# A model block: two gated FFNs around a recurrent and attention mixer

A Trainium2 kernel in raw Bass, and a series of changes to it. Each change is traced through the code, then its result is given.

The kernel takes 256 tokens of width 1024 through a gated FFN, a mixer with low-rank branches, a second FFN and a final norm. The Sync engine loads weight chunks of 256 columns into two slots of `raw`; the Scalar engine copies each to `whi`, the Vector engine puts the remainder in `wlo`, and `three` issues three matmuls per product. In each FFN, eleven groups pass through `silu` and `prod` into `hid_hi` and `hid_lo`, which the down projection reads before `add_down` adds its result into `x`. The engines run separate streams, ordered only by counting semaphores such as `lo_ready`, `multiplied`, `hid_prod` and `x_ffn_odd`. SBUF tensors come from nested scopes, so the mixer's buffers reuse bytes that the FFN scope has given back.

## The inputs

The reference program's inputs, by name, type and shape:

~~~text
x: float32 [1, 256, 1024]
rel_bias: float32 [32, 8]
norm_ffn1: float32 [1, 1024]
ffn1_gate: float32 [1, 1024, 2816]
ffn1_up: float32 [1, 1024, 2816]
ffn1_down: float32 [1, 2816, 1024]
norm_mix: float32 [1, 1024]
w_in: float32 [1, 1024, 5120]
mix_rkv: float32 [1, 3, 512]
mix_wag: float32 [1, 3, 1024]
w_lora_a: float32 [1, 1024, 64]
w_lora_b: float32 [1, 64, 512]
w0: float32 [1, 512]
a_lora_a: float32 [1, 1024, 64]
a_lora_b: float32 [1, 64, 512]
a0: float32 [1, 512]
g_lora_a: float32 [1, 1024, 160]
g_lora_b: float32 [1, 160, 512]
k_k: float32 [1, 512]
k_a: float32 [1, 512]
r_k: float32 [1, 8, 64]
ln_x_w: float32 [1, 512]
ln_x_b: float32 [1, 512]
proj_a: float32 [1, 512, 1024]
proj_b: float32 [1, 512, 1024]
w_out: float32 [1, 1024, 1024]
norm_ffn2: float32 [1, 1024]
ffn2_gate: float32 [1, 1024, 2816]
ffn2_up: float32 [1, 1024, 2816]
ffn2_down: float32 [1, 2816, 1024]
norm_final: float32 [1024]
~~~

## The kernel

This version passes the check below. Parts that the changes do not touch are left out, as marked.

~~~python
from contextlib import ExitStack
from types import SimpleNamespace
import concourse.bass as bass
from concourse import mybir
import numpy as np
F32 = mybir.dt.float32
F32R = mybir.dt.float32r
ALU = mybir.AluOpType
ACT = mybir.ActivationFunctionType
P = 128
T = 256
D = 1024
KD = D // P
FF = 2816
FT = FF // P
W = 256
H = 8
HD = 64
WM = H * HD
HT = WM // P
C = 64
NCH = T // C
DL, AL, GL = 64, 64, 160
NB, MAXD = 32, 1024
RMS_EPS = 1e-6
GN_EPS = HD * 1e-5
NEG = -1e30
KS = (8, 8, 6)
NDOWN = len(KS) * D // W
EXP_HALF = float(np.exp(-0.5))
N_FFN1 = 0
N_DOWN1 = N_FFN1 + 2 * FF // W
N_RKV = N_DOWN1 + NDOWN
N_QK = N_RKV + 3 * WM // W
N_V = N_QK + 2 * WM // W
N_GATE = N_V + WM // W
N_PROJ = N_GATE + 2 * D // W
N_OUT = N_PROJ + D // W
N_FFN2 = N_OUT + D // W
N_DOWN2 = N_FFN2 + 2 * FF // W
N_ALL = N_DOWN2 + NDOWN
VECS = {}
# ... lines 43 to 46 left out
NVEC = sum(c for _, c in VECS.values())
CONSTS = ("ident", "flip", "mean_d", "head_sum", "head_mean", "low_a", "low_r", "g2", "lev2", "lev4",
          "lev8", "lev16", "lev32")
CCOL = {name: i * P for i, name in enumerate(CONSTS)}
C_SUI, C_EPS = len(CONSTS) * P, len(CONSTS) * P + HD
C_HOT = C_EPS + 2
C_NEG = C_HOT + 384
C_ALL = C_NEG + 384
def shape_constants():
# ... lines 56 to 79 left out
    c[:H, C_NEG:C_NEG + 384] = np.where(dist < 0, NEG, 0.0)[None, :]
    return c
SIGNALS = """
x_in vec_in const_in vecT x_T x_loaded vec_ready
hi_ready lo_ready multiplied
squares mean_sq rms_ready rstd_ready h_ready hhi_ready hlo_ready
silu_done hid_prod hid_hi hid_lo down_first x_ffn_even x_ffn_odd
bias_row bias_row_sb bias_out bias_in bias_flip bias_ready
lora_in pads_zero h_diff xw_ready xa_ready xg_ready
mix_taken
tw_done ta_done tg_done tw_ready ta_ready tg_ready
# ... lines 91 to 102 left out
def trunk(nc, A, consts, out):
    bias_dram = nc.dram_tensor("bias_rows", (H, 384), F32, kind="Internal").ap()
    with ExitStack() as ctx:
        def sb(name, shape, dt=F32, scope=ctx):
            return scope.enter_context(nc.sbuf_tensor(name, shape, dt))
        sg = SimpleNamespace(**{n: ctx.enter_context(nc.semaphore(n)) for n in SIGNALS})
        w_landed = [ctx.enter_context(nc.semaphore(f"w_landed{i}")) for i in range(2)]
        bank = [ctx.enter_context(nc.psum_tensor(f"bank{i}", [P, 512], F32)) for i in range(8)]
        raw = [sb(f"w_raw{i}", [P, KD, W]) for i in range(2)]
        whi = [sb(f"w_hi{i}", [P, KD, W], F32R) for i in range(2)]
        wlo = [sb(f"w_lo{i}", [P, KD, W], F32R) for i in range(2)]
        x = sb("x", [P, KD, T])
        cst = sb("cst", [P, C_ALL])
        vec = sb("vec", [P, NVEC])
        rms = sb("rms", [P, T])
        rstd = sb("rstd", [P, T])
        bias_sb = sb("bias_sb", [H, 384])
        def mat(name):
            return cst[:, CCOL[name]:CCOL[name] + P]
        ident, flip = mat("ident"), mat("flip")
        def v(name, i):
            return vec[:, VECS[name][0] + i:VECS[name][0] + i + 1]
        with ExitStack() as sc:
            x_tok = sb("x_tok", [P, 2, D], scope=sc)
            vec_rows = sb("vec_rows", [NVEC, P], scope=sc)
            rel = sb("rel", [NB, H], scope=sc)
        with ExitStack() as sc:
            h_f = sb("h_f", [P, KD, T], scope=sc)
            hhi_f = sb("hhi_f", [P, KD, T], F32R, scope=sc)
            hlo_f = sb("hlo_f", [P, KD, T], F32R, scope=sc)
            silu = sb("silu", [P, 2, T], scope=sc)
            prod = sb("prod", [P, 2, T], scope=sc)
            hid_hi = sb("hid_hi_t", [P, FT, T], F32R, scope=sc)
            hid_lo = sb("hid_lo_t", [P, FT, T], F32R, scope=sc)
            out_tok = sb("out_tok", [P, 2, D], scope=sc)
        with ExitStack() as mix:
            def mb(name, shape, dt=F32, scope=mix):
                return sb(name, shape, dt, scope)
            r = mb("r", [P, HT, T])
            k = mb("k", [P, HT, T])
# ... lines 143 to 149 left out
            AR = mb("AR", [P, 2, HT, T])
# ... lines 151 to 163 left out
            with ExitStack() as sc:
                h_m = mb("h_m", [P, KD, T + 1], scope=sc)
                hhi_m = mb("hhi_m", [P, KD, T], F32R, scope=sc)
                hlo_m = mb("hlo_m", [P, KD, T], F32R, scope=sc)
                rkv = mb("rkv", [P, 3 * HT, T + 1], scope=sc)
                tws = mb("tws", [DL, T], scope=sc)
                tas = mb("tas", [AL, T], scope=sc)
                tg0 = mb("tg0", [P, T], scope=sc)
                tg1 = mb("tg1", [GL - P, T], scope=sc)
                with ExitStack() as sc2:
                    laB = mb("laB", [AL, 2 * WM], scope=sc2)[:, 0:WM]
                    lgA = mb("lgA", [P, KD, GL], scope=sc2)
                flat = aa[:].rearrange("p j t -> p (j t)")
                lwA = flat[:, 0:KD * DL].rearrange("p (c n) -> p c n", c=KD)
                laA = flat[:, KD * DL:2 * KD * DL].rearrange("p (c n) -> p c n", c=KD)
                lwB = run[:].rearrange("p a b -> p (a b)")[0:DL, 0:WM]
                flat = gg[:].rearrange("p j t -> p (j t)")
                lgB0, lgB1 = flat[:, 0:WM], flat[0:GL - P, WM:2 * WM]
                qk = mb("qk", [P, 2 * HT, T], scope=sc)
                va = mb("va", [P, 2, WM], scope=sc)
            with ExitStack() as sc:
                bias_w = mb("bias_w", [P, H, T], scope=sc)
                bias = mb("bias", [P, H, T], scope=sc)
# ... lines 187 to 189 left out
            with ExitStack() as sc:
                vt = mb("vt", [P, 2, WM], scope=sc)
                bct = mb("bct", [P, 2, WM], scope=sc)
                kct = mb("kct", [P, 2, WM], scope=sc)
                NR = mb("NR", [P, H, 2, P], scope=sc)
                KK = mb("KK", [P, H, 2, P], scope=sc)
                G = mb("G", [P, H, P], scope=sc)
                TT = mb("TT", [P, H, P], scope=sc)
                IU = mb("IU", [P, H, P], scope=sc)
                phi = mb("phi", [P, 2, 2, HT, C], scope=sc)
                state = mb("state", [P, NCH, HT, C], scope=sc)
                AX = mb("AX", [P, 2, H, P], scope=sc)
                AS = IU
            with ExitStack() as sc:
                ybhi = mb("ybhi", [P, HT, T], F32R, scope=sc)
                yblo = mb("yblo", [P, HT, T], F32R, scope=sc)
# ... lines 206 to 220 left out
        FFN = ((0, N_FFN1, N_DOWN1), (1, N_FFN2, N_DOWN2))
        NG = FF // W
        block = ctx.enter_context(nc.Block())
        @block.sync
        def _(sp):
            def load(n, half, slot, src, kts=KD, first=0):
                if not isinstance(n, int) or n >= 2:
                    sp.wait_ge(sg.lo_ready, n - 1)
                sp.dma_start(raw[slot][:, first:first + kts], src).then_inc(w_landed[slot], 16)
            sp.dma_start(x_tok[:], A["x"][0].rearrange("(j p) d -> p j d", p=P)).then_inc(sg.x_in, 16)
            sp.dma_start(cst[:], consts).then_inc(sg.const_in, 16)
            for f, base, down in FFN:
                load(base, base // 2, 0, gate_w[f][:, :, 0:W])
                load(base + 1, base // 2, 1, up_w[f][:, :, 0:W])
                with sp.Fori(1, NG) as i:
                    load(2 * i + base, None, 0, gate_w[f][:, :, bass.ts(i, W)])
                    load(2 * i + base + 1, None, 1, up_w[f][:, :, bass.ts(i, W)])
                with sp.Fori(0, D // W // 2) as jp:
                    for t in range(6):
                        k0 = sum(KS[:t % 3])
                        load(6 * jp + (down + t), None, t % 2,
                             down_w[f][:, k0:k0 + KS[t % 3], bass.ds(jp * (2 * W) + (t // 3) * W, W)], KS[t % 3])
                if f == 0:
                    with sp.Fori(0, 3 * WM // W // 2) as i:
                        for s in range(2):
                            load(2 * i + N_RKV + s, None, s,
                                 w_in[:, :, bass.ds(i * (2 * W) + (3 * WM + s * W), W)])
                    with sp.Fori(0, 3 * WM // W // 2) as i:
                        for s in range(2):
                            load(2 * i + N_QK + s, None, s, w_in[:, :, bass.ds(i * (2 * W) + s * W, W)])
                    with sp.Fori(0, 2 * D // W // 2) as i:
                        for s in range(2):
                            load(2 * i + N_GATE + s, None, s,
                                 w_in[:, :, bass.ds(i * (2 * W) + (6 * WM + s * W), W)])
                    with sp.Fori(0, D // W // 2) as i:
                        for s in range(2):
                            cols = bass.ds(i * (2 * W) + s * W, W)
                            sp.wait_ge(sg.lo_ready, 2 * i + N_PROJ + s - 1)
                            sp.dma_start(raw[s][:, 0:HT], proj_w[0][:, :, cols]).then_inc(w_landed[s], 16)
                            sp.dma_start(raw[s][:, HT:2 * HT], proj_w[1][:, :, cols]).then_inc(w_landed[s], 16)
                    with sp.Fori(0, D // W // 2) as i:
                        for s in range(2):
                            load(2 * i + N_OUT + s, None, s, w_out[:, :, bass.ds(i * (2 * W) + s * W, W)])
# ... lines 264 to 267 left out
        def landings(n):
            return n // 2 + 1 + max(0, min(n // 2, N_OUT // 2 - 1) - N_PROJ // 2 + 1)
        EXTRA2 = landings(N_FFN2) - (N_FFN2 // 2 + 1)
        @block.gpsimd
        def _(pool):
            row = 0
            for name, (at, cols) in VECS.items():
                src = A[name]
                flat = {1: "d -> d", 2: "l d -> (l d)", 3: "l a d -> (l a d)"}[len(src.shape)]
                src = (src if len(src.shape) == 1 else src.rearrange(flat)).rearrange("(c p) -> c p", p=P)
                pool.dma_start(vec_rows[at:at + cols, :], src).then_inc(sg.vec_in, 16)
            pool.dma_start(rel[:], A["rel_bias"]).then_inc(sg.vec_in, 16)
            pool.wait_ge(sg.bias_row_sb, 1)
            pool.dma_start(bias_dram, bias_sb[:]).then_inc(sg.bias_out, 16)
            pool.wait_ge(sg.bias_out, 16)
            pool.wait_ge(sg.x_ffn_odd, KD // 2)
            for t, name in ((lwA, "w_lora_a"), (laA, "a_lora_a"), (lgA[:], "g_lora_a")):
                pool.dma_start(t, A[name][0].rearrange("(c p) n -> p c n", p=P)).then_inc(sg.lora_in, 16)
            for t, name in ((lwB, "w_lora_b"), (laB, "a_lora_b")):
                pool.dma_start(t, A[name][0]).then_inc(sg.lora_in, 16)
            pool.dma_start(lgB0, A["g_lora_b"][0][0:P]).then_inc(sg.lora_in, 16)
            pool.dma_start(lgB1, A["g_lora_b"][0][P:GL]).then_inc(sg.lora_in, 16)
            nc.gpsimd.memset(one[:], 0.0).then_inc(sg.pads_zero, 1)
            nc.gpsimd.memset(dec[:, :, 0:1], 0.0).then_inc(sg.pads_zero, 1)
            nc.gpsimd.memset(rkv[:, :, 0:1], 0.0).then_inc(sg.pads_zero, 1)
            pool.wait_ge(sg.pads_zero, 3)
            nc.gpsimd.memset(one[:, :, 0:1], 1.0).then_inc(sg.pads_zero, 1)
            pool.wait_ge(sg.h_ready, 2 * KD)
            nc.gpsimd.tensor_tensor(diff, h_m[:, :, 0:T], h_m[:, :, 1:T + 1], ALU.subtract).then_inc(sg.h_diff, 1)
            pool.wait_ge(sg.h_diff, 1)
            def mixed(which, dst, signal):
                for c in range(KD):
                    nc.gpsimd.tensor_scalar(dst[:, c], diff[:, c], v("mix_wag", which * KD + c), None,
                                            ALU.mult).then_inc(signal, 1)
                pool.wait_ge(signal, KD)
                nc.gpsimd.tensor_tensor(dst, dst, h_m[:, :, 1:T + 1], ALU.add).then_inc(signal, 1)
            mixed(0, xa0, sg.xw_ready)
            mixed(1, xa1, sg.xa_ready)
            pool.wait_ge(sg.tw_done, 1)
            mixed(2, xa0, sg.xg_ready)
            pool.wait_ge(sg.multiplied, N_PROJ)
            pool.wait_ge(sg.xg_ready, KD + 1)
            pool.dma_start(bias_w[:], bass.AP(bias_dram.tensor, 0, [[1, P], [384, H], [1, T]])).then_inc(sg.bias_in, 16)
        @block.scalar
        def _(act):
            def hi(n, half, slot, kts=KD):
                act.wait_ge(w_landed[slot], 16 * half)
                if not isinstance(n, int) or n >= 2:
                    act.wait_ge(sg.multiplied, n - 1)
                nc.scalar.activation(whi[slot][:, 0:kts], raw[slot][:, 0:kts], ACT.Copy).then_inc(sg.hi_ready, 1)
            def hi_at(n, kts=KD):
                hi(n, landings(n), n % 2, kts)
            def norm(q, h, hview, split=None):
                for j in range(4):
                    nc.scalar.activation(hview[:, 2 * j:2 * j + 2], x[:, 2 * j:2 * j + 2],
                                         ACT.Square).then_inc(sg.squares, 1)
                act.wait_ge(sg.mean_sq, q + 1)
                nc.scalar.activation(rms[:], bank[4][:, 0:T], ACT.Sqrt,
                                     bias=cst[:, C_EPS:C_EPS + 1]).then_inc(sg.rms_ready, 1)
                if split is not None:
                    for j in range(4):
                        act.wait_ge(sg.h_ready, q * KD + 2 * j + 2)
                        nc.scalar.activation(split[:, 2 * j:2 * j + 2], hview[:, 2 * j:2 * j + 2],
                                             ACT.Copy).then_inc(sg.hhi_ready, 1)
            def ffn(f, base, down):
                extra = EXTRA2 if f else 0
                g0 = NG * f
                def body(i, nexts):
                    act.wait_ge(sg.multiplied, i * 2 + (base + 1))
                    act.wait_ge(sg.hid_prod, i + g0)
                    nc.scalar.activation(silu[:], bank[0][:], ACT.Silu).then_inc(sg.silu_done, 1)
                    nexts[0]()
                    nexts[1]()
                    act.wait_ge(sg.hid_prod, i + (g0 + 1))
                    nc.scalar.activation(hid_hi[:, bass.ds(i * 2, 2)], prod[:], ACT.Copy).then_inc(sg.hid_hi, 1)
                with act.Fori(0, NG - 1) as i:
                    body(i, [lambda s=s: hi(2 * i + (base + 2 + s), i + (base // 2 + 2 + extra), s)
                             for s in range(2)])
                body(NG - 1, [lambda s=s: hi(down + s, down // 2 + 1 + extra, s) for s in range(2)])
                def down_pair(jp, steps):
                    for t in range(2, 2 + steps):
                        hi(6 * jp + (down + t), 3 * jp + (down // 2 + t // 2 + 1 + extra), t % 2, KS[t % 3])
                if f == 0:
                    with act.Fori(0, 2) as jp:
                        down_pair(jp, 6)
                else:
                    down_pair(0, 6)
                    down_pair(1, 4)
            act.wait_ge(sg.vecT, 1)
            nc.scalar.activation(vec[:], bank[7][:, 0:NVEC], ACT.Copy).then_inc(sg.vec_ready, 1)
            for q in range(4):
                act.wait_ge(sg.x_T, q + 1)
                nc.scalar.activation(x[:, 2 * q:2 * q + 2], bank[q][:].rearrange("p (c t) -> p c t", c=2),
                                     ACT.Copy).then_inc(sg.x_loaded, 1)
            act.wait_ge(sg.x_loaded, 4)
            norm(0, h_f, h_f, hhi_f)
            hi_at(0)
            hi_at(1)
            ffn(0, N_FFN1, N_DOWN1)
            act.wait_ge(sg.x_ffn_odd, KD // 2)
            norm(1, h_m, h_m[:, :, 1:T + 1], hhi_m)
            def take(c, slot, dst, func=ACT.Copy, scale=1.0):
                act.wait_ge(sg.multiplied, N_RKV + c + 1)
                nc.scalar.activation(dst, bank[slot][:].rearrange("p (m t) -> p m t", m=2), func,
                                     scale=scale).then_inc(sg.mix_taken, 1)
            n = N_RKV
            act.wait_ge(sg.pads_zero, 4)
            for c in range(6):
                take(c, c % 2, rkv[:, 2 * c:2 * c + 2, 1:T + 1])
# ... lines 377 to 379 left out
            act.wait_ge(sg.ta_done, 1)
            nc.scalar.activation(tas[:], bank[3][0:AL, 0:T], ACT.Copy).then_inc(sg.ta_ready, 1)
            act.wait_ge(sg.z_done, 1)
            for j in range(HT):
# ... lines 384 to 392 left out
            for c in range(6, 20):
# ... lines 394 to 405 left out
                if c == 8:
                    act.wait_ge(sg.tg_done, 1)
                    nc.scalar.activation(tg0[:], bank[4][:, 0:T], ACT.Sigmoid).then_inc(sg.tg_ready, 1)
                    nc.scalar.activation(tg1[:], bank[5][0:GL - P, 0:T], ACT.Sigmoid).then_inc(sg.tg_ready, 1)
                if c == 9:
                    act.wait_ge(sg.kk_ss, 1)
# ... lines 412 to 477 left out
            for c in range(4):
                act.wait_ge(sg.merged, c + 1)
                nc.scalar.activation(mhi[:, 2 * c:2 * c + 2], mg[:, 2 * c:2 * c + 2], ACT.Copy).then_inc(sg.m_hi, 1)
                hi_at(N_PROJ + c + 2)
            for c in range(4):
                hi_at(N_OUT + c + 2)
            act.wait_ge(sg.x_mix, 4)
            norm(2, h_f, h_f, hhi_f)
            ffn(1, N_FFN2, N_DOWN2)
            act.wait_ge(sg.x_ffn_odd, KD)
            norm(3, h_f, h_f)
            for q in (1, 3):
                act.wait_ge(sg.final_T, q + 1)
                nc.scalar.activation(out_tok[:, q // 2, (q % 2) * 512:(q % 2 + 1) * 512], bank[q][:],
                                     ACT.Copy).then_inc(sg.final_copied_act, 1)
        @block.vector
        def _(dve):
            chain = [0]
            def link(ins):
                chain[0] += 1
                ins.then_inc(sg.dve_chain, 1)
                dve.wait_ge(sg.dve_chain, chain[0])
            def lo(n, slot, kts=KD):
                dve.wait_ge(sg.hi_ready, n + 1)
                nc.vector.tensor_tensor(wlo[slot][:, 0:kts], raw[slot][:, 0:kts],
                                        whi[slot][:, 0:kts].bitcast(F32), ALU.subtract).then_inc(sg.lo_ready, 1)
            def norm(q, gain, hview, split=None):
                dve.wait_ge(sg.rms_ready, q + 1)
                link(nc.vector.reciprocal(rstd[:], rms[:]))
                for c in range(KD):
                    nc.vector.scalar_tensor_tensor(out=hview[:, c], in0=x[:, c], scalar=v(gain, c), in1=rstd[:],
                                                   op0=ALU.mult, op1=ALU.mult).then_inc(sg.h_ready, 1)
                if split is not None:
                    for j in range(4):
                        dve.wait_ge(sg.hhi_ready, 4 * q + j + 1)
                        nc.vector.tensor_tensor(split[1][:, 2 * j:2 * j + 2], hview[:, 2 * j:2 * j + 2],
                                                split[0][:, 2 * j:2 * j + 2].bitcast(F32),
                                                ALU.subtract).then_inc(sg.hlo_ready, 1)
            def ffn(f, base, down):
                g0 = NG * f
                def body(i, nexts):
                    nexts[0]()
                    dve.wait_ge(sg.multiplied, i * 2 + (base + 2))
                    dve.wait_ge(sg.silu_done, i + (g0 + 1))
                    dve.wait_ge(sg.hid_lo, i + g0)
                    nc.vector.tensor_tensor(prod[:], silu[:], bank[1][:].rearrange("p (m t) -> p m t", m=2),
                                            ALU.mult).then_inc(sg.hid_prod, 1)
                    nexts[1]()
                    dve.wait_ge(sg.hid_hi, i + (g0 + 1))
                    nc.vector.tensor_tensor(hid_lo[:, bass.ds(i * 2, 2)], prod[:],
                                            hid_hi[:, bass.ds(i * 2, 2)].bitcast(F32),
                                            ALU.subtract).then_inc(sg.hid_lo, 1)
                with dve.Fori(0, NG - 1) as i:
                    body(i, [lambda s=s: lo(2 * i + (base + 2 + s), s) for s in range(2)])
                body(NG - 1, [lambda s=s: lo(down + s, s) for s in range(2)])
                def add_down(jp, half, m):
                    if m == 0:
                        dve.wait_ge(sg.down_first, 2 * jp + (half + f * (D // W) + 1))
                    else:
                        dve.wait_ge(sg.multiplied, 6 * jp + (down + 3 * half + 3))
                    xt = x[:, bass.ds(4 * jp + (2 * half + m), 1)].rearrange("p a t -> p (a t)")
                    nc.vector.scalar_tensor_tensor(out=xt, in0=bank[2 + m][:, 0:T], scalar=0.5, in1=xt,
                                                   op0=ALU.mult, op1=ALU.add)\
                        .then_inc((sg.x_ffn_even, sg.x_ffn_odd)[m], 1)
                def down_pair(jp, steps):
                    for t in range(6):
                        if t < steps:
                            lo(6 * jp + (down + t + 2), t % 2, KS[(t + 2) % 3])
                        if t % 3 == 1:
                            add_down(jp, t // 3, 0)
                            add_down(jp, t // 3, 1)
                if f == 0:
                    with dve.Fori(0, 2) as jp:
                        down_pair(jp, 6)
                else:
                    down_pair(0, 6)
                    down_pair(1, 4)
            dve.wait_ge(sg.bias_row, 1)
            nc.vector.tensor_tensor(bias_sb[:], bank[6][0:H, 0:384], cst[0:H, C_NEG:C_NEG + 384],
                                    ALU.add).then_inc(sg.bias_row_sb, 1)
            dve.wait_ge(sg.vec_ready, 1)
            norm(0, "norm_ffn1", h_f, (hhi_f, hlo_f))
            lo(0, 0)
            lo(1, 1)
            ffn(0, N_FFN1, N_DOWN1)
            dve.wait_ge(sg.x_ffn_odd, KD // 2)
            link(nc.vector.memset(h_m[:, :, 0:1], 0.0))
            norm(1, "norm_mix", h_m[:, :, 1:T + 1], (hhi_m, hlo_m))
            def shift_mix(which, dst, chunk):
                dve.wait_ge(sg.mix_taken, chunk)
                src = rkv[:, which * HT:(which + 1) * HT]
                link(nc.vector.tensor_tensor(kt[:], src[:, :, 0:T], src[:, :, 1:T + 1], ALU.subtract))
                for j in range(HT):
                    last = nc.vector.scalar_tensor_tensor(out=dst[:, j], in0=kt[:, j], scalar=v("mix_rkv", which * HT + j),
                                                          in1=src[:, j, 1:T + 1], op0=ALU.mult, op1=ALU.add)
                link(last)
            view = lambda t: t[:].rearrange("p j (q c) -> p (j q) c", c=C)
            bank2 = lambda i: bank[i][:].rearrange("p (m t) -> p m t", m=2)
            for c in range(20):
                lo(N_RKV + c + 2, c % 2)
                if c == 1:
                    shift_mix(0, r, 2)
# ... lines 580 to 673 left out
            for J in range(2):
                def mask(name, n):
                    return mat(name).unsqueeze(1).to_broadcast([P, n, P])
                for q in range(8):
                    dve.wait_ge(sg.pair_done, 8 * J + q + 1)
# ... lines 679 to 748 left out
            for c in range(4):
# ... lines 750 to 757 left out
                nc.vector.tensor_tensor(mlo[:, 2 * c:2 * c + 2], mg[:, 2 * c:2 * c + 2],
                                        mhi[:, 2 * c:2 * c + 2].bitcast(F32), ALU.subtract).then_inc(sg.m_lo, 1)
                lo(N_PROJ + c + 2, c % 2)
            for c in range(4):
                lo(N_OUT + c + 2, c % 2)
                dve.wait_ge(sg.multiplied, N_OUT + c + 1)
                nc.vector.tensor_tensor(x[:, 2 * c:2 * c + 2], x[:, 2 * c:2 * c + 2], bank2(4 + c % 2),
                                        ALU.add).then_inc(sg.x_mix, 1)
            dve.wait_ge(sg.x_mix, 4)
            norm(2, "norm_ffn2", h_f, (hhi_f, hlo_f))
            ffn(1, N_FFN2, N_DOWN2)
            dve.wait_ge(sg.x_ffn_odd, KD)
            norm(3, "norm_final", h_f)
            for q in (0, 2):
                dve.wait_ge(sg.final_T, q + 1)
                nc.vector.tensor_copy(out_tok[:, q // 2, (q % 2) * 512:(q % 2 + 1) * 512], bank[q][:])\
                    .then_inc(sg.final_copied, 1)
        @block.tensor
        def _(pe):
            mm = nc.tensor.matmul
            def part(dst, lhsT, rhs, start=False):
                return mm(dst, lhsT, rhs, start=start, stop=True, skip_group_check=True)
            def three(dst, slot, k_, cols, xh, xl, start, stop):
                mm(dst, whi[slot][:, k_, cols], xl, start=start, stop=False)
                mm(dst, wlo[slot][:, k_, cols], xh, start=False, stop=False)
                return mm(dst, whi[slot][:, k_, cols], xh, start=False, stop=stop)
            def columns(dst, slot, hh, hl, q=None, ks=range(KD)):
                for m in range(2):
                    for c in ks:
                        if q is not None and m == 0 and c % 2 == 0:
                            pe.wait_ge(sg.hlo_ready, 4 * q + c // 2 + 1)
                        last = three(dst[:, m * T:(m + 1) * T], slot, c, slice(m * P, (m + 1) * P),
                                     hh[:, c], hl[:, c], c == ks[0], c == ks[-1])
                return last
            def norm(q, hview):
                for c in range(KD):
                    if c % 2 == 0:
                        pe.wait_ge(sg.squares, 4 * q + c // 2 + 1)
                    last = mm(bank[4][:, 0:T], mat("mean_d"), hview[:, c], start=c == 0, stop=c == KD - 1)
                last.then_inc(sg.mean_sq, 1)
            def ffn(f, base, down, q):
                g0 = NG * f
                def chunk(i, s, q_=None):
                    pe.wait_ge(sg.lo_ready, 2 * i + (base + 1 + s))
                    pe.wait_ge((sg.silu_done, sg.hid_prod)[s], i + g0)
                    columns(bank[s], s, hhi_f, hlo_f, q_).then_inc(sg.multiplied, 1)
                chunk(0, 0, q)
                chunk(0, 1)
                with pe.Fori(1, NG) as i:
                    chunk(i, 0)
                    chunk(i, 1)
                with pe.Fori(0, D // W // 2) as jp:
                    for t in range(6):
                        part_, s, half = t % 3, t % 2, t // 3
                        k0 = sum(KS[:part_])
                        pe.wait_ge(sg.lo_ready, 6 * jp + (down + t + 1))
                        pe.wait_ge(sg.hid_lo, g0 + (k0 + KS[part_]) // 2)
                        for m in range(2):
                            if part_ == 0:
                                pe.wait_ge((sg.x_ffn_even, sg.x_ffn_odd)[m], 2 * jp + (f * (D // W) + half))
                            for c in range(KS[part_]):
                                last = three(bank[2 + m][:, 0:T], s, c, slice(m * P, (m + 1) * P),
                                             hid_hi[:, k0 + c], hid_lo[:, k0 + c],
                                             k0 + c == 0, k0 + c == FT - 1)
                            if part_ == 2 and m == 0:
                                last.then_inc(sg.down_first, 1)
                        last.then_inc(sg.multiplied, 1)
            pe.wait_ge(sg.const_in, 16)
            pe.wait_ge(sg.x_in, 16)
# ... lines 827 to 839 left out
            def product(c, s, q=None):
                pe.wait_ge(sg.lo_ready, N_RKV + c + 1)
                if not isinstance(c, int) or c >= 2:
                    pe.wait_ge(sg.mix_taken, c - 1)
                columns(bank[s], s, hhi_m, hlo_m, q).then_inc(sg.multiplied, 1)
            product(0, 0, 1)
            product(1, 1)
            with pe.Fori(2, 6, 2) as c:
                product(c, 0)
                product(c + 1, 1)
            def lora_in(dst, w, xs, rows):
                for c in range(KD):
                    last = mm(dst, w[:, c, rows], xs[:, c], start=c == 0, stop=c == KD - 1)
                return last
            pe.wait_ge(sg.lora_in, 16 * 7)
            pe.wait_ge(sg.xw_ready, KD + 1)
            lora_in(bank[2][0:DL, 0:T], lwA, xa0, slice(0, DL)).then_inc(sg.tw_done, 1)
            pe.wait_ge(sg.xa_ready, KD + 1)
            lora_in(bank[3][0:AL, 0:T], laA, xa1, slice(0, AL)).then_inc(sg.ta_done, 1)
            pe.wait_ge(sg.tw_ready, 1)
            for j in range(HT):
# ... lines 861 to 864 left out
            for j in range(HT):
                last = part(bank[2 + j // 2][:, (j % 2) * T:(j % 2 + 1) * T], laB[:, j * P:(j + 1) * P], tas[:],
                            True)
            last.then_inc(sg.a_done, 1)
            product(6, 0)
            product(7, 1)
            pe.wait_ge(sg.xg_ready, KD + 1)
            lora_in(bank[4][:, 0:T], lgA, xa0, slice(0, P))
            lora_in(bank[5][0:GL - P, 0:T], lgA, xa0, slice(P, GL)).then_inc(sg.tg_done, 1)
            product(8, 0)
            pe.wait_ge(sg.kk_sq, 1)
# ... lines 876 to 881 left out
            for j in range(HT):
                dst = bank[4 + j // 2][:, (j % 2) * T:(j % 2 + 1) * T]
                mm(dst, lgB0[:, j * P:(j + 1) * P], tg0[:], start=True, stop=False)
                last = mm(dst, lgB1[:, j * P:(j + 1) * P], tg1[:], start=False, stop=True)
            last.then_inc(sg.g_done, 1)
            for c in range(10, 12):
# ... lines 888 to 896 left out
                last.then_inc(sg.multiplied, 1)
            with pe.Fori(12, 18, 2) as c:
                product(c, 0)
                product(c + 1, 1)
# ... lines 901 to 1083 left out
_INS = ("x", "rel_bias", "norm_ffn1", "ffn1_gate", "ffn1_up", "ffn1_down", "norm_mix", "w_in", "mix_rkv",
        "mix_wag", "w_lora_a", "w_lora_b", "w0", "a_lora_a", "a_lora_b", "a0", "g_lora_a", "g_lora_b", "k_k",
        "k_a", "r_k", "ln_x_w", "ln_x_b", "proj_a", "proj_b", "w_out", "norm_ffn2", "ffn2_gate", "ffn2_up",
        "ffn2_down", "norm_final")
def kernel(**inputs):
# ... lines 1089 to 1092 left out
    for name in _INS:
        a = np.ascontiguousarray(inputs[name])
        arrays[f"in_{name}"] = a
        args[name] = nc.dram_tensor(f"in_{name}", a.shape, mybir.dt.from_np(a.dtype), kind="ExternalInput").ap()
    arrays["in_consts"] = shape_constants()
    consts = nc.dram_tensor("in_consts", (P, C_ALL), F32, kind="ExternalInput").ap()
    out = nc.dram_tensor("out_x", (1, T, D), F32, kind="ExternalOutput").ap()
# ... lines 1100 to 1103 left out
~~~

## The check

Each version is built for the chip and then run in the instruction-level simulator with its race detector on. The run must end, and the outputs must be finite and agree with the reference within bounds. A version can fail by a data race (a PSUM bank conflict among them), a semaphore race, a deadlock, NaN or inf, wrong values, a read of memory that it has not written, or a refusal by the build. The simulator fills memory that was never written with NaN and refuses most reads of bytes that still belong to an earlier tile.

## Change 1, to the kernel above

~~~diff
--- before.py
+++ after.py
@@ -519,7 +519,6 @@
                     nexts[0]()
                     dve.wait_ge(sg.multiplied, i * 2 + (base + 2))
                     dve.wait_ge(sg.silu_done, i + (g0 + 1))
-                    dve.wait_ge(sg.hid_lo, i + g0)
                     nc.vector.tensor_tensor(prod[:], silu[:], bank[1][:].rearrange("p (m t) -> p m t", m=2),
                                             ALU.mult).then_inc(sg.hid_prod, 1)
                     nexts[1]()
~~~

The change removes the Vector engine's wait on `hid_lo` that stood before the multiply writing `prod` in the `ffn` body. Two things are to be checked: whether the previous group's `hid_lo` subtraction has finished reading `prod` before the next multiply overwrites it, and whether the Scalar engine's copy from `prod` into `hid_hi` has finished before that same overwrite.

In the first FFN (`base = 0`, `g0 = 0`) group 0 on the Vector engine issues `lo(2, 0)`, the multiply, `lo(3, 1)` and the subtraction that reads `prod` and increments `hid_lo`. Group 1 issues `lo(4, 0)` and then the multiply that writes `prod` again. The waits left ahead of it are `hi_ready` at 5, `multiplied` at 4 and `silu_done` at 2. The fourth `multiplied` comes from `chunk(1, 1)`, which waited for `lo_ready` 4 and so vouches for `lo(3, 1)`. The other two rest on `multiplied` 3, `hid_prod` 1 and a load that waited for `lo_ready` 3. None of them includes the `hid_lo` increment, so the overwrite of `prod` is unordered with the subtraction's read.

The Scalar engine's copy from `prod` increments `hid_hi`, and group 0 waits for `hid_hi` 1 before subtracting. That reader has finished.

The Trainium skill's page "VectorE: DVE Perf Modes" finds its same-engine read-after-write hazard gone once one op intervenes, as `lo(4, 0)` does here. What is shown to break is the detector's rule; a chip's result is not shown.

Verdict: it fails with a data race.

Result: the version failed with a data race.

~~~text
RaceCondition: Single-core race (core 0)
WRITE(prod) without proper synchronization with prior op READ(prod) which is DVE instruction #20, but this WRITE is only synchronized with DVE instructions through #19.
Prior Instruction I-1017 : DVE TensorTensor out=[dt.float32r@hid_lo_t_set:R[DVE_tmp_1024][[5632, 128], [1, 512]]] in=[dt.float32@prod_set:[[512, 128], [1, 512]], dt.float32@hid_hi_t_set:R[DVE_tmp_1022][[5632, 128], [1, 512]]] op=AluOpType.subtract  update:S[hid_lo]++1
Current Instruction I-1011 : DVE TensorTensor wait:S[silu_done]>=R[DVE_tmp_1008] out=[dt.float32@prod_set:[[512, 128], [1, 512]]] in=[dt.float32@silu_set:[[512, 128], [1, 512]], dt.float32@bank1_set:[[512, 128], [1, 512]]] op=AluOpType.mult  update:S[hid_prod]++1
~~~

## Change 2, to the kernel above

This one passes the check and is taken as given; a later change starts from it.

~~~diff
--- before.py
+++ after.py
@@ -281,12 +281,12 @@
             pool.dma_start(bias_dram, bias_sb[:]).then_inc(sg.bias_out, 16)
             pool.wait_ge(sg.bias_out, 16)
             pool.wait_ge(sg.x_ffn_odd, KD // 2)
-            for t, name in ((lwA, "w_lora_a"), (laA, "a_lora_a"), (lgA[:], "g_lora_a")):
-                pool.dma_start(t, A[name][0].rearrange("(c p) n -> p c n", p=P)).then_inc(sg.lora_in, 16)
+            for t, name in ((lwA, "w_lora_a"), (laA, "a_lora_a"), (lgA, "g_lora_a")):
+                pool.dma_start(t[:], A[name][0].rearrange("(c p) n -> p c n", p=P)).then_inc(sg.lora_in, 16)
             for t, name in ((lwB, "w_lora_b"), (laB, "a_lora_b")):
-                pool.dma_start(t, A[name][0]).then_inc(sg.lora_in, 16)
-            pool.dma_start(lgB0, A["g_lora_b"][0][0:P]).then_inc(sg.lora_in, 16)
-            pool.dma_start(lgB1, A["g_lora_b"][0][P:GL]).then_inc(sg.lora_in, 16)
+                pool.dma_start(t[:], A[name][0]).then_inc(sg.lora_in, 16)
+            pool.dma_start(lgB0[:], A["g_lora_b"][0][0:P]).then_inc(sg.lora_in, 16)
+            pool.dma_start(lgB1[:], A["g_lora_b"][0][P:GL]).then_inc(sg.lora_in, 16)
             nc.gpsimd.memset(one[:], 0.0).then_inc(sg.pads_zero, 1)
             nc.gpsimd.memset(dec[:, :, 0:1], 0.0).then_inc(sg.pads_zero, 1)
             nc.gpsimd.memset(rkv[:, :, 0:1], 0.0).then_inc(sg.pads_zero, 1)
~~~

## Change 3, to the kernel above

~~~diff
--- before.py
+++ after.py
@@ -117,6 +117,7 @@
         rms = sb("rms", [P, T])
         rstd = sb("rstd", [P, T])
         bias_sb = sb("bias_sb", [H, 384])
+        idle = sb("idle", [P, 2])
         def mat(name):
             return cst[:, CCOL[name]:CCOL[name] + P]
         ident, flip = mat("ident"), mat("flip")
@@ -280,7 +281,7 @@
             pool.wait_ge(sg.bias_row_sb, 1)
             pool.dma_start(bias_dram, bias_sb[:]).then_inc(sg.bias_out, 16)
             pool.wait_ge(sg.bias_out, 16)
-            pool.wait_ge(sg.x_ffn_odd, KD // 2)
+            pool.wait_ge(sg.x_ffn_odd, 1 + KD // 2)
             for t, name in ((lwA, "w_lora_a"), (laA, "a_lora_a"), (lgA[:], "g_lora_a")):
                 pool.dma_start(t, A[name][0].rearrange("(c p) n -> p c n", p=P)).then_inc(sg.lora_in, 16)
             for t, name in ((lwB, "w_lora_b"), (laB, "a_lora_b")):
@@ -334,15 +335,18 @@
                 g0 = NG * f
                 def body(i, nexts):
                     act.wait_ge(sg.multiplied, i * 2 + (base + 1))
-                    act.wait_ge(sg.hid_prod, i + g0)
+                    if not isinstance(i, int) or i + g0 > 0:
+                        act.wait_ge(sg.hid_prod, i + g0)
                     nc.scalar.activation(silu[:], bank[0][:], ACT.Silu).then_inc(sg.silu_done, 1)
                     nexts[0]()
                     nexts[1]()
                     act.wait_ge(sg.hid_prod, i + (g0 + 1))
                     nc.scalar.activation(hid_hi[:, bass.ds(i * 2, 2)], prod[:], ACT.Copy).then_inc(sg.hid_hi, 1)
-                with act.Fori(0, NG - 1) as i:
-                    body(i, [lambda s=s: hi(2 * i + (base + 2 + s), i + (base // 2 + 2 + extra), s)
-                             for s in range(2)])
+                def nexts(i):
+                    return [lambda s=s: hi(2 * i + (base + 2 + s), i + (base // 2 + 2 + extra), s) for s in range(2)]
+                body(0, nexts(0))
+                with act.Fori(1, NG - 1) as i:
+                    body(i, nexts(i))
                 body(NG - 1, [lambda s=s: hi(down + s, down // 2 + 1 + extra, s) for s in range(2)])
                 def down_pair(jp, steps):
                     for t in range(2, 2 + steps):
@@ -364,7 +368,7 @@
             hi_at(0)
             hi_at(1)
             ffn(0, N_FFN1, N_DOWN1)
-            act.wait_ge(sg.x_ffn_odd, KD // 2)
+            act.wait_ge(sg.x_ffn_odd, 1 + KD // 2)
             norm(1, h_m, h_m[:, :, 1:T + 1], hhi_m)
             def take(c, slot, dst, func=ACT.Copy, scale=1.0):
                 act.wait_ge(sg.multiplied, N_RKV + c + 1)
@@ -484,7 +488,7 @@
             act.wait_ge(sg.x_mix, 4)
             norm(2, h_f, h_f, hhi_f)
             ffn(1, N_FFN2, N_DOWN2)
-            act.wait_ge(sg.x_ffn_odd, KD)
+            act.wait_ge(sg.x_ffn_odd, 1 + KD)
             norm(3, h_f, h_f)
             for q in (1, 3):
                 act.wait_ge(sg.final_T, q + 1)
@@ -519,7 +523,8 @@
                     nexts[0]()
                     dve.wait_ge(sg.multiplied, i * 2 + (base + 2))
                     dve.wait_ge(sg.silu_done, i + (g0 + 1))
-                    dve.wait_ge(sg.hid_lo, i + g0)
+                    if not isinstance(i, int) or i + g0 > 0:
+                        dve.wait_ge(sg.hid_lo, i + g0)
                     nc.vector.tensor_tensor(prod[:], silu[:], bank[1][:].rearrange("p (m t) -> p m t", m=2),
                                             ALU.mult).then_inc(sg.hid_prod, 1)
                     nexts[1]()
@@ -527,8 +532,11 @@
                     nc.vector.tensor_tensor(hid_lo[:, bass.ds(i * 2, 2)], prod[:],
                                             hid_hi[:, bass.ds(i * 2, 2)].bitcast(F32),
                                             ALU.subtract).then_inc(sg.hid_lo, 1)
-                with dve.Fori(0, NG - 1) as i:
-                    body(i, [lambda s=s: lo(2 * i + (base + 2 + s), s) for s in range(2)])
+                def nexts(i):
+                    return [lambda s=s: lo(2 * i + (base + 2 + s), s) for s in range(2)]
+                body(0, nexts(0))
+                with dve.Fori(1, NG - 1) as i:
+                    body(i, nexts(i))
                 body(NG - 1, [lambda s=s: lo(down + s, s) for s in range(2)])
                 def add_down(jp, half, m):
                     if m == 0:
@@ -552,6 +560,8 @@
                 else:
                     down_pair(0, 6)
                     down_pair(1, 4)
+            nc.vector.memset(idle[:, 0:1], 0.0).then_inc(sg.x_ffn_even, 1)
+            nc.vector.memset(idle[:, 1:2], 0.0).then_inc(sg.x_ffn_odd, 1)
             dve.wait_ge(sg.bias_row, 1)
             nc.vector.tensor_tensor(bias_sb[:], bank[6][0:H, 0:384], cst[0:H, C_NEG:C_NEG + 384],
                                     ALU.add).then_inc(sg.bias_row_sb, 1)
@@ -560,7 +570,7 @@
             lo(0, 0)
             lo(1, 1)
             ffn(0, N_FFN1, N_DOWN1)
-            dve.wait_ge(sg.x_ffn_odd, KD // 2)
+            dve.wait_ge(sg.x_ffn_odd, 1 + KD // 2)
             link(nc.vector.memset(h_m[:, :, 0:1], 0.0))
             norm(1, "norm_mix", h_m[:, :, 1:T + 1], (hhi_m, hlo_m))
             def shift_mix(which, dst, chunk):
@@ -766,7 +776,7 @@
             dve.wait_ge(sg.x_mix, 4)
             norm(2, "norm_ffn2", h_f, (hhi_f, hlo_f))
             ffn(1, N_FFN2, N_DOWN2)
-            dve.wait_ge(sg.x_ffn_odd, KD)
+            dve.wait_ge(sg.x_ffn_odd, 1 + KD)
             norm(3, "norm_final", h_f)
             for q in (0, 2):
                 dve.wait_ge(sg.final_T, q + 1)
@@ -799,7 +809,8 @@
                 g0 = NG * f
                 def chunk(i, s, q_=None):
                     pe.wait_ge(sg.lo_ready, 2 * i + (base + 1 + s))
-                    pe.wait_ge((sg.silu_done, sg.hid_prod)[s], i + g0)
+                    if not isinstance(i, int) or i + g0 > 0:
+                        pe.wait_ge((sg.silu_done, sg.hid_prod)[s], i + g0)
                     columns(bank[s], s, hhi_f, hlo_f, q_).then_inc(sg.multiplied, 1)
                 chunk(0, 0, q)
                 chunk(0, 1)
@@ -814,7 +825,7 @@
                         pe.wait_ge(sg.hid_lo, g0 + (k0 + KS[part_]) // 2)
                         for m in range(2):
                             if part_ == 0:
-                                pe.wait_ge((sg.x_ffn_even, sg.x_ffn_odd)[m], 2 * jp + (f * (D // W) + half))
+                                pe.wait_ge((sg.x_ffn_even, sg.x_ffn_odd)[m], 2 * jp + (f * (D // W) + half + 1))
                             for c in range(KS[part_]):
                                 last = three(bank[2 + m][:, 0:T], s, c, slice(m * P, (m + 1) * P),
                                              hid_hi[:, k0 + c], hid_lo[:, k0 + c],
~~~

The change adds an `idle` buffer whose two memsets increment `x_ffn_even` and `x_ffn_odd` once, raises the waits shown on them by one, and peels the first `ffn` group. Two things are to be checked: whether every wait on `x_ffn_even` and `x_ffn_odd` counts the added increment, and whether the peeled `body(0, nexts(0))` and shortened `Fori` keep every semaphore count in step.

`add_down` with `m == 1` runs twice per `jp`, four times per FFN, and `m == 0` as often. With one memset increment each, both semaphores end the first FFN at 5 and the second at 9. GpSimd, Scalar and Vector wait for `1 + KD // 2` = 5, and Scalar and Vector later for `1 + KD` = 9, so all odd adds are counted, and each even add stands ahead of its odd one in the Vector engine's stream. The Tensor engine's wait, `2 * jp + (f * (D // W) + half + 1)`, runs 1, 2, 3, 4 and then 5 to 8. That is the memset plus every earlier add out of the same bank, so in the down projection a bank is rewritten only after `add_down` has read its last sum.

`body(0, nexts(0))`, `i` from 1 to 9 and `body(NG - 1, ...)` make 11 groups on both engines. The new guards drop a wait only where `i + g0` is 0, a wait for zero; in the second FFN `g0` is 11 and the waits for 11 stay. At `i = 0` in the first FFN the calls `hi` get `n` = 2 and 3, not below 2, so they still wait for `multiplied` 1 and 2. Each group still increments every semaphore as often.

Verdict: it passes the check.

Result: the version passed the check.

## Change 4, on top of change 3

~~~diff
--- before.py
+++ after.py
@@ -368,7 +368,7 @@
             hi_at(0)
             hi_at(1)
             ffn(0, N_FFN1, N_DOWN1)
-            act.wait_ge(sg.x_ffn_odd, 1 + KD // 2)
+            act.wait_ge(sg.x_ffn_odd, KD // 2)
             norm(1, h_m, h_m[:, :, 1:T + 1], hhi_m)
             def take(c, slot, dst, func=ACT.Copy, scale=1.0):
                 act.wait_ge(sg.multiplied, N_RKV + c + 1)
@@ -488,7 +488,7 @@
             act.wait_ge(sg.x_mix, 4)
             norm(2, h_f, h_f, hhi_f)
             ffn(1, N_FFN2, N_DOWN2)
-            act.wait_ge(sg.x_ffn_odd, 1 + KD)
+            act.wait_ge(sg.x_ffn_odd, KD)
             norm(3, h_f, h_f)
             for q in (1, 3):
                 act.wait_ge(sg.final_T, q + 1)
~~~

The change lowers the Scalar engine's two waits on `x_ffn_odd`, before `norm(1, ...)` and `norm(3, ...)`, to `KD // 2` and `KD`. Two things are to be checked: whether the squares written to `h_m` touch no bytes of `ffn` buffers still being read, and whether the last `add_down` into `x` has finished before `ACT.Square` reads `x[:, 6:8]`.

Before `norm(1, ...)` the Scalar engine's last `hi` has `n` = 6 + 22 + 7 = 35 and waits for `multiplied` 34, that is 22 gate and up chunks plus 12 down chunks. The Trainium skill's page "TensorE: Matmul & The Clock Gate" says matmuls complete in program order, so all reads of `hhi_f`, `hlo_f`, `hid_hi_t` and `hid_lo_t` are over. The last down part had itself waited for `hid_lo` 11, which closes `prod` and `silu`. The squares in `h_m` overwrite nothing live.

`x_ffn_odd` gets one increment from the `idle` memset and one each for chunks 1, 3, 5 and 7 of `x`. A count of `KD // 2` = 4 is the memset plus chunks 1, 3 and 5. `multiplied` 34 shows that the last sums are in `bank[2]` and `bank[3]`, not that they were added.

`norm` issues its four squares with no further wait, and `j = 3` reads `x[:, 6:8]` while chunks 6 and 7 may still be written. The read of `x` races. The wait for `KD` has the same gap of one, but `norm(1, ...)` meets it first.

Verdict: it fails with a data race.

Result: the version failed with a data race.

~~~text
RaceCondition: Single-core race (core 0)
READ(x) without proper synchronization with prior op WRITE(x) which is DVE instruction #80, but this READ is only synchronized with DVE instructions through #78.
Prior Instruction I-1133 : DVE TensorScalarPtr out=[dt.float32@x_set:R[DVE_tmp_1131][[2048, 128], [1, 256]]] in=[dt.float32@bank2_set:[[512, 128], [1, 256]], 0.5, dt.float32@x_set:R[DVE_tmp_1131][[2048, 128], [1, 256]]] op0=AluOpType.mult reverse0=False op1=AluOpType.add reverse1=False apply_transpose=False is_tensor_scalar_addr=False is_scalar_tensor_tensor=True is_tensor_tensor_scan=False negate_second_output=False  update:S[x_ffn_even]++1
[cut]
~~~

## Change 5, on top of change 2

~~~diff
--- before.py
+++ after.py
@@ -171,8 +171,8 @@
                 tg0 = mb("tg0", [P, T], scope=sc)
                 tg1 = mb("tg1", [GL - P, T], scope=sc)
                 with ExitStack() as sc2:
-                    laB = mb("laB", [AL, 2 * WM], scope=sc2)[:, 0:WM]
                     lgA = mb("lgA", [P, KD, GL], scope=sc2)
+                    laB = mb("laB", [AL, WM], scope=sc2)
                 flat = aa[:].rearrange("p j t -> p (j t)")
                 lwA = flat[:, 0:KD * DL].rearrange("p (c n) -> p c n", c=KD)
                 laA = flat[:, KD * DL:2 * KD * DL].rearrange("p (c n) -> p c n", c=KD)
~~~

The change allocates `lgA` before `laB` and makes `laB` a whole tensor of `WM` columns instead of a slice of `2 * WM`. Two things are to be checked: whether the matmuls before `a_done` read the same `laB` columns that the DMA wrote, and whether writes to `qk` and `va` reach the bytes of `lgA` only after the matmuls before `tg_done` have read them.

`laB` is now 64 rows of 512 columns. The DMA fills `laB[:]`, and the matmuls before `a_done` read `laB[:, j * P:(j + 1) * P]` for `j` from 0 to 3, columns 0 to 511. Those are the same columns, behind the wait for `lora_in`, so this place holds.

`sc2` closes before `qk` is allocated, so `qk` begins at the first byte of `sc2`. In the version it starts from, `laB` held bytes 0 to 4095 of that space and `lgA` began under `qk` tile 4, each tile being 1024 bytes. Now `lgA` covers bytes 0 to 5119, tiles 0 to 4. Chunks 6 to 9 are the `N_QK` chunks, two `qk` tiles each, and `take` for chunk 6 needs only `multiplied` 34 + 6 + 1 = 41, the end of `product(6, 0)`.

The Tensor engine runs `product(7, 1)` and waits for `xg_ready` before `lora_in(bank[4][:, 0:T], lgA, xa0, slice(0, P))`. In the lines printed, the Scalar engine waits for `tg_done` only at `c == 8`. Its write of `qk` tiles 0 and 1 is unordered with that read, and `lgA` can hold query values.

Verdict: it fails with a data race.

Result: the version failed with a data race.

~~~text
RaceCondition: Single-core race (core 0)
READ(lgA) without proper synchronization with prior op WRITE(qk) which is Activation instruction #105, but this READ is only synchronized with Activation instructions through #95.
Prior Instruction I-612 : ACT Activation wait:S[multiplied]>=41 out=[dt.float32@qk_set:[[2048, 128], [1, 512]]] in=[dt.float32@bank0_set:[[512, 128], [1, 512]], 0, 0.125, 0] func=ActivationFunctionType.Copy  update:S[mix_taken]++1
Current Instruction I-2655 :  PE Matmult wait:S[xg_ready]>=9 out=[dt.float32@bank4_set:[[512, 128], [1, 256]]] in=[dt.float32@gates_set:[[4096, 128], [1, 256]], dt.float32@lgA_set:[[1280, 128], [1, 128]]] start_tensor_calc=True stop_tensor_calc=False tile_size=(128, 128) tile_position=(0, 0) 
~~~

## Change 6, on top of change 3

~~~diff
--- before.py
+++ after.py
@@ -335,18 +335,15 @@
                 g0 = NG * f
                 def body(i, nexts):
                     act.wait_ge(sg.multiplied, i * 2 + (base + 1))
-                    if not isinstance(i, int) or i + g0 > 0:
-                        act.wait_ge(sg.hid_prod, i + g0)
+                    act.wait_ge(sg.hid_prod, i + g0)
                     nc.scalar.activation(silu[:], bank[0][:], ACT.Silu).then_inc(sg.silu_done, 1)
                     nexts[0]()
                     nexts[1]()
                     act.wait_ge(sg.hid_prod, i + (g0 + 1))
                     nc.scalar.activation(hid_hi[:, bass.ds(i * 2, 2)], prod[:], ACT.Copy).then_inc(sg.hid_hi, 1)
-                def nexts(i):
-                    return [lambda s=s: hi(2 * i + (base + 2 + s), i + (base // 2 + 2 + extra), s) for s in range(2)]
-                body(0, nexts(0))
-                with act.Fori(1, NG - 1) as i:
-                    body(i, nexts(i))
+                with act.Fori(0, NG - 1) as i:
+                    body(i, [lambda s=s: hi(2 * i + (base + 2 + s), i + (base // 2 + 2 + extra), s)
+                             for s in range(2)])
                 body(NG - 1, [lambda s=s: hi(down + s, down // 2 + 1 + extra, s) for s in range(2)])
                 def down_pair(jp, steps):
                     for t in range(2, 2 + steps):
~~~

The change returns the Scalar engine's `ffn` loop to `Fori(0, NG - 1)` with an unconditional wait on `hid_prod`, while the Vector engine keeps its first group peeled. Two things are to be checked: whether the `hid_prod` wait at `i = 0` with `g0 = 0` can pass before any increment, and whether the `hi` calls still match the `hi_ready` counts that `lo` waits for.

At `i = 0` with `g0 = 0` the restored line asks for `hid_prod` at 0 or more, which is true of any count. The first `ACT.Silu` is then held by `multiplied` 1, from `chunk(0, 0)`, as its input needs. In group `i` the line asks for `i + g0`, the number of multiplies that have read `silu` before, so `silu` is not overwritten early. In the second FFN `g0` is 11 and the first group waits for 11. The wait neither blocks at the start nor admits too much.

`hi_at(0)` and `hi_at(1)` bring `hi_ready` to 2, and group `i` adds `hi` for chunks `2 * i + 2` and `2 * i + 3`. `lo` for those chunks waits for `2 * i + 3` and `2 * i + 4`, exactly these counts. At `i = 0` the chunk number is now a loop expression, so `hi` waits for `multiplied` 1 and 2, the values that the integers 2 and 3 gave.

`Fori(0, NG - 1)` and `body(NG - 1, ...)` make 10 + 1 groups; the Vector engine has 1 + 9 + 1. `silu_done` and `hid_hi` rise once per group, so its waits, up to 11 in the first FFN and 22 in the second, are met.

Verdict: it passes the check.

Result: the version passed the check.
